# A change to a kernel

A Trainium2 kernel in raw Bass. Each change is traced through the code before it is run; then its result is given, and at the end why.

## The inputs

From the reference program:

~~~python
D_MODEL = 1024
BATCH = 1
SEQ = 256
DEPTH = 2
HEAD_DIM = 64
DIL_PAIRS = ((128, 1), (512, 4), (2048, 16))
N_DIL_GROUPS = len(DIL_PAIRS)
DIL_HEADS_PER_GROUP = 4
DIL_HEADS = N_DIL_GROUPS * DIL_HEADS_PER_GROUP
SB_HEADS = 4
DIL_WIDTH = DIL_HEADS * HEAD_DIM
SB_WIDTH = SB_HEADS * HEAD_DIM
DIL_OUT_WIDTH = DIL_HEADS_PER_GROUP * HEAD_DIM
N_BRANCHES = 2
IN_COLS = 3 * DIL_WIDTH + 3 * SB_WIDTH + N_BRANCHES * D_MODEL
D_FF = 2816
CONV_WIDTH = 3
ROPE_THETA = 500000.0
ROPE_DIM = HEAD_DIM // 4
Q_BLOCK = 128
NORM_EPS = 1e-5
MAX_POS_OFFSET = 4096
MASK_VALUE = -1e30
DEPTH_2 = 1
D_MIX = D_MODEL
GDN_WIDTH = D_MIX // 2
GDN_HEAD_DIM = 128
GDN_HEADS = GDN_WIDTH // GDN_HEAD_DIM
GDN_CHUNK = 64
LRU_WIDTH = D_MIX - GDN_WIDTH
LRU_BLOCKS = 8
LRU_BLOCK_DIM = LRU_WIDTH // LRU_BLOCKS
LRU_C = 8.0
CONV_WIDTH_2 = 4
D_FF_2 = 4 * D_MODEL
EPS = 1e-6
SPLIT_SIZES = (3 * GDN_WIDTH, GDN_WIDTH, GDN_HEADS, GDN_HEADS, LRU_WIDTH, LRU_WIDTH)
IN_COLS_2 = sum(SPLIT_SIZES)
def setup_inputs(seed=0):
    out = dict(first_inputs(seed))
    for name, value in second_inputs(seed + 1).items():
        if name != "x":
            out[name + "_2"] = value
    return out
def setup_inputs(seed=0):
    import zlib
    import numpy as np
    out = dict(_drawn_inputs(seed))
    spreads = {}
    factors = {'conv_b': 3.338,
     'norm_mix_w_2': 3.584,
     'gdn_norm_w_2': 18.183,
     'lru_conv_b_2': 10.263,
     'lru_gate_a_b_2': 200.0,
     'lru_gate_x_b_2': 64.0,
     'norm_mlp_w_2': 11.406,
     'final_norm_w_2': 21.888}
    for name, (base, spread) in spreads.items():
        noise = np.random.default_rng([zlib.crc32(name.encode()), seed]).standard_normal(out[name].shape)
        drawn = base * np.exp(spread * noise) if base else spread * noise
        out[name] = __import__('jax').numpy.asarray(drawn.astype(out[name].dtype))
    for name, factor in factors.items():
        out[name] = (out[name] * factor).astype(out[name].dtype)
    return out
~~~

## The kernel

This version passes the check below. Parts that the changes do not touch are left out, as marked.

~~~python
from contextlib import ExitStack
import numpy as np
import concourse.bass as bass
from concourse import mybir
F32 = mybir.dt.float32
F32R = mybir.dt.float32r
I32 = mybir.dt.int32
ACT = mybir.ActivationFunctionType
ALU = mybir.AluOpType
P = 128
T = 256
NB = T // P
D = 1024
KD = D // P
DEPTH = 2
# ... lines 16 to 25 left out
FF_TILES = FF // P
# ... lines 27 to 30 left out
GH = 4
# ... lines 32 to 62 left out
SLAB = 2048
RING = 3
BANK_SC, BANK_T, BANK_O = 3, 5, 7
Y_ORDER = ((0, 0), (0, 1), (1, 0), (1, 1))
Y_BANKS = (BANK_SC, BANK_SC + 1, BANK_T + 1, BANK_O)
# ... lines 68 to 82 left out
    for base in (0, HEAD):
# ... lines 84 to 145 left out
def lru_blocks(a):
    out = np.zeros((P, 2, LT, P), np.float32)
    for n, name in enumerate(("lru_gate_a_w_2", "lru_gate_x_w_2")):
# ... lines 149 to 151 left out
    return np.reshape(out, (P, -1))
class Slab:
    def __init__(self, n, stage, src, chunks, cols, index):
# ... lines 155 to 160 stand in the diff
        self.stages = {}
        self.readers = []
        self.kinds = []
        self.counts = {}
        self.firsts = 0
        for l in range(DEPTH):
# ... lines 167 to 179 left out
            for half, (f0, n) in enumerate(PARTS1):
                for j in range(n // 2):
                    c = (f0 + 2 * j) * P
                    self.add((l, "up", half), w["w_up"][l][:, c:c + 256], "fa")
                    self.add((l, "up", half), w["w_up"][l][:, FF + c:FF + c + 256], "fb")
# ... lines 185 to 195 left out
        for half, r in (("lru", GH * P), ("gdn", 0)):
            for c in range(4):
                self.add((2, "out", half), w["w_out_2"][0][r:r + LT * P, 256 * c:256 * c + 256], "xs")
        for half, (f0, n) in enumerate(PARTS2):
            for j in range(n // 2):
                c = (f0 + 2 * j) * P
                self.add((2, "up", half), w["w_ff1_2"][0][:, c:c + 256], "f2")
# ... lines 203 to 205 left out
            for p in range(n // 2):
                r = (f0 + 2 * p) * P
                self.add((2, "down", half), w["w_ff2_2"][0][r:r + 2 * P, :], None)
                self.slabs[-1].freed = ("y_piece", p + 1)
        self.place()
        lows = {"split_lo": 0, "pool_lo": 0}
        for s in self.slabs:
            if s.tiles:
                s.freed = ("main_tile", s.tiles[-1] + 1)
            s.raw = s.n < RAWS
            if s.raw:
# ... lines 217 to 223 stand in the diff
        index = len(self.stages.setdefault(stage, []))
        s = Slab(len(self.slabs), stage, src, rows // P, cols, index)
        s.kind = kind
        self.slabs.append(s)
        self.stages[stage].append(s)
# ... lines 229 to 231 left out
    def down(self, stage, src, f0, n):
        for c in range(4):
            for piece in range(2):
                r = (f0 + piece * n // 2) * P
                self.add(stage, src[r:r + n // 2 * P, 256 * c:256 * c + 256], None)
# ... lines 237 to 247 left out
    def place(self):
        self.banks, self.at = [], []
        room = 0
        for t, kind in enumerate(self.kinds):
# ... lines 252 to 265 left out
class Count:
    def __init__(self):
        self.covered, self.taken, self.sent = {}, {}, {}
    def due(self, name, value):
        fresh = value > self.covered.get(name, 0)
        if fresh:
            self.covered[name] = value
        return fresh
# ... lines 274 to 279 left out
SEMS = [
    "load_consts", "load_rest", "load_params", "load_x0", "load_x1", "load_x2", "load_x3", "load_pos", "load_rows", "load_lru", "stored",
    "slab_in0", "slab_in1", "slab_in2",
    "split_hi", "split_lo", "pool_lo", "main_tile", "first_piece",
    "x_turned", "x_tile", "square", "sq_added", "xg_full", "xg_hi", "xg_lo", "stat_sum", "var", "rs_guess", "rstd", "rtok_sum", "rtok",
# ... lines 285 to 289 left out
    "a_tile", "a_tap", "a_conv", "a_silu", "a_scaled", "h_tile", "r_tile", "r_square",
    "c_tile", "c_tap", "c_conv", "c_silu", "b_rows", "b_turned", "ba_tile", "lg_tile", "z_tile", "z_silu",
    "d_cum", "d_rows", "d_sum", "d_spread", "d_turned", "d_kk", "d_x0", "d_ax", "d_x", "d_xt", "d_new", "d_state", "d_pred",
    "d_out", "e_beta", "e_rate", "e_shift", "e_log", "e_decay", "e_cum", "e_last", "e_edec", "e_ecum", "e_erow",
# ... lines 294 to 300 stand in the diff
    plan = Plan(w)
    with ExitStack() as ctx:
        S = {n: ctx.enter_context(nc.semaphore(n)) for n in SEMS}
        def sb(name, cols, dt=F32):
            return ctx.enter_context(nc.sbuf_tensor("sb_" + name, [P, cols], dt))[:, :]
        raw = sb("raw", SLOTS * SLAB)
        w_hi = sb("w_hi", SLOTS * SLAB, F32R)
        w_lo = sb("w_lo", SLOTS * SLAB, F32R)
        xt = sb("xt", KD * T)
        xg_hi = sb("xg_hi", KD * T, F32R)
# ... lines 311 to 321 left out
        psum = ctx.enter_context(nc.psum_tensor("psum", [P, 8, 512], F32))
# ... lines 323 to 336 left out
        def tl(buf, i, n=T):
            return buf[:, i * n:(i + 1) * n]
# ... lines 339 to 362 left out
        AT, XT, MM = (tl(mats, i, 1024) for i in range(3))
# ... lines 364 to 371 left out
        gain_rows, y_out = scratch[:, 0:D], scratch[:, D:3 * D]
# ... lines 373 to 396 left out
        def hid_parts(first=0):
            return lambda i: (hid_hi(first + i), hid_lo(first + i))
        def by_chunk(buf, s):
            return part(buf, s).rearrange("p (k c) -> p k c", k=s.chunks)
# ... lines 401 to 416 left out
        Y_VAR, Y_GUESS, Y_TMP, Y_RS = (sm(4 + NB * i, NB) for i in range(4))
# ... lines 418 to 445 left out
        HALVES = (slice(0, HALF), slice(HALF, P))
# ... lines 447 to 454 left out
        def _(eng):
            q = Count()
            eng.dma_start(cst[:, 0:EARLY], consts_d[:, 0:EARLY]).then_inc(S["load_consts"], 16)
            for s in plan.slabs:
                if s.n >= SLOTS:
                    name, value = plan.slabs[s.n - SLOTS].low
                    if q.due(name, value):
                        eng.wait_ge(S[name], value)
                eng.dma_start(by_chunk(raw, s), s.src.rearrange("(k p) c -> p k c", p=P))\
                    .then_inc(S[f"slab_in{s.n % SLOTS}"], 16)
                if s.n == 0:
                    eng.dma_start(par, params_d).then_inc(S["load_params"], 16)
                    for n in range(4):
                        cols = slice(n * 2 * P, (n + 1) * 2 * P)
                        eng.dma_start(x_in.rearrange("p (b d) -> p b d", b=NB)[:, :, cols],
                                      w["x"][0].rearrange("(b p) d -> p b d", p=P)[:, :, cols]).then_inc(S[f"load_x{n}"], 16)
                if s.n == 2:
                    eng.dma_start(COS.bitcast(I32), w["positions"].to_broadcast([P, T])).then_inc(S["load_pos"], 16)
                    eng.dma_start(cst[:, EARLY:], consts_d[:, EARLY:]).then_inc(S["load_rest"], 16)
                if s.stage == (2, "in") and s.index == 3:
                    if q.due("q_tile", 12 * DEPTH):
                        eng.wait_ge(S["q_tile"], 12 * DEPTH)
                    eng.dma_start(l_w, lru_d).then_inc(S["load_lru"], 16)
                if s.stage == (2, "up", 0) and s.index == 3:
                    if q.due("x_tile", KD + 24 * DEPTH + 2 * KD):
                        eng.wait_ge(S["x_tile"], KD + 24 * DEPTH + 2 * KD)
                    if q.due("hid_lo", LO_BEFORE_MLP):
                        eng.wait_ge(S["hid_lo"], LO_BEFORE_MLP)
# ... lines 483 to 490 stand in the diff
        @block.tensor
        def _(pe):
            q = Count()
            def mul(ps, lhsT, rhs, start=True, stop=True):
                return nc.tensor.matmul(ps, lhsT, rhs, start=start, stop=stop, skip_group_check=True)
            def sides(s, t, j):
                c = slice(j * P, j * P + P)
                ps = main_bank(t)[0:s.cols, :] if s.kind == "ba" else main_bank(t)
                return ps, c, lambda a: by_parity(a)[:, j, :] if s.kind == "vd" else a[:, c]
# ... lines 500 to 509 stand in the diff
            def high_tile(s, t, j, act, base, k0=0, first=True, middle=None, chunks=None):
                chunks = chunks or range(s.chunks)
                bank, half = plan.at[t]
                if first and chunks[0] == 0 and half == 0 and bank >= RING:
                    for before in plan.banks[bank - RING]:
                        for name, value in plan.readers[before]:
                            if q.due(name, value):
                                pe.wait_ge(S[name], value)
                if q.due("split_hi", s.n + 1 - RAWS):
                    pe.wait_ge(S["split_hi"], s.n + 1 - RAWS)
                hi = by_chunk(w_hi, s)
                ps, c, mine = sides(s, t, j)
                for k in chunks:
                    if q.due(act[1], base + k0 + k + 1):
                        pe.wait_ge(S[act[1]], base + k0 + k + 1)
                    if middle and k == 3 * s.chunks // 4:
                        middle()
                    starts = first and k == 0
                    if plan.kinds[t] in plan.WIDE:
                        mul(whole_bank(t), hi[:, k, c], hid_pair(act[2] + k0 + k), starts, False)
                        continue
                    ah, al = act[0](k0 + k)
                    if s.kind in ("v", "vd"):
                        mul(ps, mine(ah), hi[:, k, :], starts and half == 0, False)
                        mul(ps, mine(al), hi[:, k, :], False, False)
                    else:
                        w = hi[:, k, :] if s.kind == "ba" else hi[:, k, c]
                        mul(ps, w, ah, starts and half == 0, False)
                        mul(ps, w, al, False, False)
# ... lines 539 to 544 stand in the diff
                ps, c, mine = sides(s, t, j)
                for k in chunks:
                    ends = last and k == s.chunks - 1
                    if plan.kinds[t] in plan.WIDE:
                        mm = mul(ps, lo[:, k, c], hid_hi(act[2] + k0 + k), False, ends)
                        continue
                    ah, al = act[0](k0 + k)
                    if s.kind in ("v", "vd"):
                        mm = mul(ps, mine(ah), lo[:, k, :], False, ends)
                    else:
                        mm = mul(ps, lo[:, k, :] if s.kind == "ba" else lo[:, k, c], ah, False, ends)
                if last and chunks[-1] == s.chunks - 1:
                    mm.then_inc(S["main_tile"], 1)
                return mm
            def slab_two(s, act, base, between, amid=lambda i: None):
                for j, t in enumerate(s.tiles):
                    main_tile(s, t, j, act, base, middle=lambda: amid(2 * s.index + j))
                    between(2 * s.index + j)
            def down(stage, base, n):
                for s in plan.stages[stage]:
                    last = s.index % 2 == 1
                    tiles = s.tiles if last else plan.slabs[s.n + 1].tiles
                    for j, t in enumerate(tiles):
                        mm = main_tile(s, t, j, hid, base, 0 if not last else n // 2, not last, last)
                    if not last:
                        mm.then_inc(S["first_piece"], 1)
            def stat(two=False):
                kinds = 2 if two else 1
                pe.wait_ge(S["sq_added"], q.next("sq_added", (KD - 1) * kinds))
                for n in range(kinds):
                    mul(psum[:, BANK_T + n, 0:T], C("ones"), SUMS[n]).then_inc(S["stat_sum"], 1)
# ... lines 576 to 586 left out
            hid = (hid_parts(), "hid_lo", 0)
            xg_base = hid_base = 0
# ... lines 589 to 616 left out
            for l in range(DEPTH):
# ... lines 618 to 681 left out
                def dil_c(pu):
# ... lines 683 to 686 left out
                    if q.due("hid_lo", hid_base + 2):
                        pe.wait_ge(S["hid_lo"], hid_base + 2)
                    h0, qb = units(2 * pu)
                    c = T * (h0 // 2) + qb * P
                    for i, (g, kb) in enumerate(dil_blocks(qb)):
# ... lines 692 to 697 left out
                for s in plan.stages[(l, "in")]:
# ... lines 699 to 713 left out
                    def between(i):
                        if i == (0 if l else 2):
                            stat()
                        if i == (3 if l else 5):
                            token_factor(2 * l + 1, True)
                    if s.raw:
                        for j in range(2):
                            between(2 * s.index + j)
                    elif s.index == (0 if l else 1):
                        opening(s, xg, xg_base, between)
                    else:
                        slab_two(s, xg, xg_base, between)
# ... lines 726 to 728 left out
                for kind, m in PROJ_ORDER:
                    if kind == "pa":
                        main_tile(sa, sa.tiles[m], m, (hid_parts(10), "hid_lo", 10), hid_base + 2)
                    else:
# ... lines 733 to 739 stand in the diff
                for half, (f0, n) in enumerate(PARTS1):
                    for s in plan.stages[(l, "up", half)]:
                        if half or s.index:
                            slab_two(s, xg, xg_base, lambda i: None)
                        else:
                            opening(s, xg, xg_base, lambda i: None if i else stat())
                    down((l, "down", half), hid_base, n)
                    hid_base += n
# ... lines 748 to 773 left out
            def norm_sums(first, src, read):
                if q.due(*read):
                    pe.wait_ge(S[read[0]], read[1])
                for c in range(4):
                    if q.due("e_square", first + c + 1):
                        pe.wait_ge(S["e_square"], first + c + 1)
                    mul(psum[0:8, BANK_O, 0:T], C("pick", 7 - c, 15 - c), tl(src, c), c == 0, c == 3)\
                        .then_inc(S["d_sum"], 1)
            def spread(bank, rows):
                for n, c in enumerate(rows):
# ... lines 784 to 905 left out
            def spread_out():
                if q.due("e_rs", 1):
                    pe.wait_ge(S["e_rs"], 1)
                spread(BANK_SC, (0, 1))
# ... lines 910 to 915 stand in the diff
                        if i == 18:
                            turn_x(5)
                            level_ax(6)
# ... lines 919 to 922 left out
                        level_x(i // 3 * 2 - 6)
                    if i == 13:
                        norm_sums(0, sq, ("e_kdec", 1))
# ... lines 926 to 933 stand in the diff
                        decay_rows()
                    if i == 7:
                        products_k()
# ... lines 937 to 965 left out
                if s.kind == "ba":
                    for chunks in (range(0, KD - 3), range(KD - 3, KD)):
                        main_tile(s, s.tiles[0], 0, xg, xg_base, chunks=chunks)
                    between(0)
                else:
                    slab_two(s, xg, xg_base, between, amid)
            xg_base += KD
            def residual():
                if q.due("x_tile", X_TOTAL):
                    pe.wait_ge(S["x_tile"], X_TOTAL)
                for n, (b, half) in enumerate(Y_ORDER):
                    for i in range(4):
                        nc.tensor.matmul(psum[:, Y_BANKS[n], i * P:i * P + P], tl(xt, 4 * half + i)[:, b * P:b * P + P],
                                         C("ident"), start=i == 0, stop=False, is_transpose=True, skip_group_check=True)
            def by_token(s, b):
                name, value = s.low
                if q.due(name, value):
                    pe.wait_ge(S[name], value)
                hi, lo = by_chunk(w_hi, s), by_chunk(w_lo, s)
                tokens = slice(b * P, b * P + P)
                for half in range(2):
                    c = slice(512 * half, 512 * half + 512)
                    ps = psum[:, Y_BANKS[NB * b + half], :]
                    for k in range(2):
                        i = 2 * s.index + k
                        if q.due("hid_lo", hid_base + i + 1):
                            pe.wait_ge(S["hid_lo"], hid_base + i + 1)
# ... lines 993 to 996 left out
                    if ends:
                        mm.then_inc(S["y_sum"], 1)
# ... lines 999 to 1010 left out
            for half, (f0, n) in enumerate(PARTS2):
                def between(i):
# ... lines 1013 to 1016 left out
                for s in plan.stages[(2, "up", half)]:
                    if half or s.index:
                        slab_two(s, xg, xg_base, between)
                    else:
                        opening(s, xg, xg_base, between)
                if half < LAST:
                    down((2, "down", half), hid_base, n)
                    hid_base += n
            pieces = plan.stages[(2, "down", LAST)]
            for s in pieces[:-2]:
                for b in range(NB):
                    mm = by_token(s, b)
                mm.then_inc(S["y_piece"], 1)
# ... lines 1030 to 1033 left out
        def _(act):
# ... lines 1035 to 1038 left out
            def f(out_, in_, func, **kw):
                return nc.scalar.activation(out_, in_, func, **kw)
            def split(n):
# ... lines 1042 to 1044 left out
                assert not s.raw
                if q.due(f"slab_in{n % SLOTS}", 16 * (n // SLOTS + 1)):
                    act.wait_ge(S[f"slab_in{n % SLOTS}"], 16 * (n // SLOTS + 1))
                if n >= SLOTS:
                    name, value = plan.slabs[n - SLOTS].freed
                    if q.due(name, value):
                        act.wait_ge(S[name], value)
                f(part(w_hi, s), part(raw, s), ACT.Copy).then_inc(S["split_hi"], 1)
# ... lines 1053 to 1057 left out
            def square_room(m, kinds=1, n=0):
# ... lines 1059 to 1065 left out
                        q.next("sq_added", adds)
                        q.next("stat_sum", sums)
                if m >= 2:
                    if q.due("sq_added", q.taken["sq_added"] - adds + kinds * (max(m - 2, 1) - 1) + n + 1):
# ... lines 1070 to 1080 stand in the diff
                f(GUESS, VAR, ACT.Ln).then_inc(S["act_step"], q.one("act_step"))
                act.wait_ge(S["act_step"], q.sent["act_step"])
                f(GUESS, GUESS, ACT.Exp, scale=-0.5).then_inc(S["rs_guess"], 1)
            def hid_high(i, src):
                f(hid_hi(i), src, ACT.Copy).then_inc(S["hid_hi"], 1)
            def first_square(m):
                f(tl(sq, m % 4), tl(xt, m), ACT.Square).then_inc(S["square"], 1)
# ... lines 1088 to 1090 left out
            for m in range(KD):
                if q.due("x_tile", m + 1):
                    act.wait_ge(S["x_tile"], m + 1)
                f(tl(xg_full, m), tl(xt, m), ACT.Copy, scale=col("norm_mix0", m)).then_inc(S["xg_full"], q.one("xg_full"))
# ... lines 1095 to 1099 left out
                for i in range(2 * m - 10, 2 * m - 8 if m < KD - 1 else KD):
                    if i >= 0:
                        act.wait_ge(S["xg_full"], i + 1)
                        f(tl(xg_hi, i), tl(xg_full, i), ACT.Copy).then_inc(S["xg_hi"], 1)
# ... lines 1104 to 1110 left out
            for l in range(DEPTH):
                guess()
                slabs = plan.stages[(l, "in")]
                for s in slabs:
                    tick = s.index - TICK0
                    def sb_tick(h):
# ... lines 1117 to 1123 left out
                        f(log, log, ACT.Exp, scale=-1.0).then_inc(S["act_step"], q.one("act_step"))
# ... lines 1125 to 1130 left out
                    def dil_turned(u):
                        if q.due("dil_turned", 8 * l + u + 1):
                            act.wait_ge(S["dil_turned"], 8 * l + u + 1)
                        f(pT_of(u), psum[:, BANK_T + u % 2, :], ACT.Copy).then_inc(S["dil_pT"], 1)
# ... lines 1135 to 1139 left out
                    def take(s):
                        if s.kind in ("v", "vd"):
                            first = 0 if s.kind == "v" else NB
                            for j, t in enumerate(s.tiles):
# ... lines 1144 to 1148 left out
                                f(tl(v_tok, j, 1024)[:, v0:v0 + T], main_bank(t), ACT.Copy,
                                  scale=rtok[:, first + j:first + j + 1]).then_inc(S["v_tile"], 1)
# ... lines 1151 to 1169 left out
                    if tick <= 0:
                        take(s)
                        split(s.n + SLOTS)
                        if l == 0 and s.index == 1:
# ... lines 1174 to 1176 left out
                            f(COS, SINR, ACT.Sin, scale=0.5).then_inc(S["sine"], 1)
# ... lines 1178 to 1184 left out
                for i in range(2):
                    f(by_parity(hid_hi(10 + i)), parted(tl(psum[:, BANK_O, :], i)), ACT.Copy).then_inc(S["hid_hi"], 1)
# ... lines 1187 to 1206 left out
                for half, (f0, n) in enumerate(PARTS1):
                    for s in plan.stages[(l, "up", half)]:
# ... lines 1209 to 1211 left out
                        for j in range(2):
                            i = f0 + s.index // 2 * 2 + j
                            r = i % 4
                            if s.kind == "fa":
# ... lines 1216 to 1218 left out
                                f(tl(y_conv, r), tl(AB, r, T + 2)[:, 2:], ACT.Identity,
                                         scale=col(f"conv_w{l}", 2 * FF_TILES + i), bias=col(f"conv_b{l}", i))\
# ... lines 1221 to 1251 left out
            def soft_log(dst, src):
                f(dst, src, ACT.Abs).then_inc(S["act_step"], q.one("act_step"))
                act.wait_ge(S["act_step"], q.sent["act_step"])
                f(dst, dst, ACT.Exp, scale=-1.0).then_inc(S["act_step"], q.one("act_step"))
# ... lines 1256 to 1262 left out
            def row_guess():
# ... lines 1264 to 1266 left out
                f(N_GUESS, N_GUESS, ACT.Exp, scale=-0.5).then_inc(S["e_guess"], 1)
# ... lines 1268 to 1275 left out
            def v_token(b):
# ... lines 1277 to 1280 left out
                for h in range(GH):
                    ins = f(tl(v_tk, GH * b + h, P), psum[:, BANK_O, h * P:h * P + P], ACT.Copy,
                            scale=k_norm[:, GH * b + h:GH * b + h + 1])
                ins.then_inc(S["e_vtok"], 1)
            def new_values(b, dst):
# ... lines 1286 to 1289 left out
                for h in range(GH):
                    ins = f(tl(dst, h, P), psum[:, BANK_SC, h * P:h * P + P], ACT.Copy,
                            scale=k_gain[:, GH * b + h:GH * b + h + 1])
                ins.then_inc(S["e_new"], 1)
            def turned_x(lv):
                for b in range(NB):
# ... lines 1296 to 1298 left out
                    whole = heads(tl(XT, b, 512))
                    if lv == LEVELS - 1:
                        f(whole[HALVES[0], :, HALVES[1]], turned_[HALVES[0]], ACT.Copy).then_inc(S["e_xt"], 1)
                    elif lv == LEVELS - 2:
                        f(whole[HALVES[0], :, HALVES[0]], turned_[HALVES[0]], ACT.Copy)
                        f(whole[HALVES[1], :, HALVES[1]], turned_[HALVES[1]], ACT.Copy).then_inc(S["e_xt"], 1)
                    else:
                        f(tl(XC, b), psum[:, pair(b)[1], 0:T], ACT.Copy).then_inc(S["e_xt"], 1)
# ... lines 1307 to 1320 left out
            for s in plan.stages[(2, "in")]:
# ... lines 1322 to 1326 left out
                if n == 1:
                    if q.due("ba_tile", 1):
                        act.wait_ge(S["ba_tile"], 1)
                    f(beta.rearrange("p (b c) -> p b c", b=NB), ba_v[:, :, 0:4], ACT.Exp, scale=-1.0).then_inc(S["e_beta"], 1)
# ... lines 1331 to 1353 left out
                    f(GUESS, GUESS, ACT.Exp, scale=-0.5).then_inc(S["rs_guess"], 1)
# ... lines 1355 to 1362 left out
                if n == 4:
                    for b in range(NB):
                        if q.due("d_x0", b + 1):
                            act.wait_ge(S["d_x0"], b + 1)
                        f(tl(XX, b), psum[:, pair(b)[0], 0:T], ACT.Copy).then_inc(S["e_x"], 1)
# ... lines 1368 to 1370 left out
                if n == 5:
# ... lines 1372 to 1376 left out
                    f(k_guess, k_guess, ACT.Exp, scale=-0.5).then_inc(S["e_kguess"], 1)
# ... lines 1378 to 1409 left out
                if n == 10:
# ... lines 1411 to 1417 left out
                    for t in range(LT):
                        f(l_a[t], tl(l_r, t), ACT.Exp, scale=l_rate[:, t:t + 1]).then_inc(S["l_decay"], q.one("l_decay"))
                    if q.due("d_state", 1):
                        act.wait_ge(S["d_state"], 1)
                    f(state, psum[:, BANK_SC + 1, :], ACT.Copy).then_inc(S["e_state"], 1)
                    if q.due("d_xt", last_level):
                        act.wait_ge(S["d_xt"], last_level)
                    for t in range(LT):
                        f(tl(l_t, t), tl(l_r, t), ACT.Tanh, scale=l_rate[:, t:t + 1]).then_inc(S["l_tanh"], q.one("l_tanh"))
# ... lines 1427 to 1431 left out
                if n == 11:
# ... lines 1433 to 1441 left out
                    f(l_scan, l_scan, ACT.Tanh, scale=GELU_C).then_inc(S["l_gelu"], 1)
                    if q.due("l_minus", 1):
                        act.wait_ge(S["l_minus"], 1)
                    f(l_t, l_t, ACT.Sqrt, scale=-1.0).then_inc(S["l_root"], 1)
# ... lines 1446 to 1477 left out
            for half, (f0, n) in enumerate(PARTS2):
                for s in plan.stages[(2, "up", half)]:
# ... lines 1480 to 1490 left out
            for b in range(NB):
                for half in range(2):
                    act.wait_ge(S["y_sum"], NB * b + half + 1)
                    f(tl(sq, half, 512), psum[:, Y_BANKS[NB * b + half], :], ACT.Square, scale=D ** -0.5,
                      accum_out=Y_SUM[half][:, b:b + 1]).then_inc(S["y_square"], 1)
                act.wait_ge(S["y_var"], b + 1)
# ... lines 1497 to 1502 stand in the diff
            v = nc.vector
            def stt(out_, a, scalar, b, op0, op1):
                return v.scalar_tensor_tensor(out=out_, in0=a, scalar=scalar, in1=b, op0=op0, op1=op1)
            def split(n):
                if n >= len(plan.slabs) or plan.slabs[n].low[0] != "split_lo":
                    return
# ... lines 1509 to 1514 stand in the diff
                dve.wait_ge(S["xg_hi"], q.next("xg_hi"))
                stt(tl(xg_lo, m), tl(xt, m), gain(m), tl(xg_hi, m).bitcast(F32), ALU.mult, ALU.subtract)\
                    .then_inc(S["xg_lo"], 1)
            def x_add(m, t):
                if q.due("main_tile", paired(t)):
                    dve.wait_ge(S["main_tile"], paired(t))
                if plan.kinds[t] == "xs":
                    v.tensor_tensor(tl(xt, m), tl(xt, m), main_bank(t), ALU.add).then_inc(S["x_tile"], 1)
                    return
                bank = whole_bank(t)
                v.tensor_tensor(tl(xt, m), tl(xt, m), bank[:, 0:T], ALU.add).then_inc(S["dve_step"], q.one("dve_step"))
                dve.wait_ge(S["dve_step"], q.sent["dve_step"])
                v.tensor_tensor(tl(xt, m), tl(xt, m), bank[:, T:2 * T], ALU.add).then_inc(S["x_tile"], 1)
            def x_stage(slabs, gain, ahead=2, x_first=False):
                for s in slabs:
                    for j, t in enumerate(s.tiles):
                        m = t - first_tile(slabs)
                        x_add(m, t)
                        if gain and len(slabs) == 4 and s is slabs[2] and j and not x_first:
                            split(slabs[1].n + SLOTS)
                        if gain and m:
                            x_low(m - 1, gain)
                    if not gain:
                        split(s.n + SLOTS)
                    elif s is slabs[-1]:
                        x_low(KD - 1, gain)
# ... lines 1541 to 1543 left out
                        if ahead == 2:
# ... lines 1545 to 1549 left out
            def newton(var, guess_, tmp, dst, signal):
                v.tensor_tensor(tmp, guess_, guess_, ALU.mult).then_inc(S["dve_step"], q.one("dve_step"))
                dve.wait_ge(S["dve_step"], q.sent["dve_step"])
                stt(tmp, tmp, -0.5, var, ALU.mult, ALU.mult).then_inc(S["dve_step"], q.one("dve_step"))
                dve.wait_ge(S["dve_step"], q.sent["dve_step"])
                stt(dst, tmp, 1.5, guess_, ALU.add, ALU.mult).then_inc(S[signal], q.one(signal))
# ... lines 1556 to 1570 left out
            def hid_low(i, src):
                dve.wait_ge(S["hid_hi"], q.next("hid_hi"))
                v.tensor_tensor(hid_lo(i), src, hid_hi(i).bitcast(F32), ALU.subtract).then_inc(S["hid_lo"], 1)
            def angles():
# ... lines 1575 to 1585 left out
                v.tensor_scalar(SIN, SIN, ROUND, None, ALU.subtract).then_inc(S["dve_step"], q.one("dve_step"))
                dve.wait_ge(S["dve_step"], q.sent["dve_step"])
                for c in TWO_PI:
                    stt(COSR, SIN, -c, COSR, ALU.mult, ALU.add).then_inc(S["dve_step"], q.one("dve_step"))
# ... lines 1590 to 1605 left out
            for m in range(KD):
                if q.due("x_turned", m + 1):
                    dve.wait_ge(S["x_turned"], m + 1)
                v.tensor_copy(tl(xt, m), turned(m)).then_inc(S["x_tile"], 1)
                if 4 <= m < 7:
                    add_square(m - 3)
            for m in range(KD):
                dve.wait_ge(S["xg_hi"], q.next("xg_hi"))
                v.tensor_tensor(tl(xg_lo, m), tl(xg_full, m), tl(xg_hi, m).bitcast(F32), ALU.subtract).then_inc(S["xg_lo"], 1)
# ... lines 1615 to 1623 left out
            for l in range(DEPTH):
# ... lines 1625 to 1717 left out
                for i in range(2):
                    dve.wait_ge(S["hid_hi"], q.next("hid_hi"))
                    v.tensor_tensor(by_parity(hid_lo(10 + i)), parted(tl(psum[:, BANK_O, :], i)),
                                    by_parity(hid_hi(10 + i).bitcast(F32)), ALU.subtract).then_inc(S["hid_lo"], 1)
# ... lines 1722 to 1747 left out
                for half, (f0, n) in enumerate(PARTS1):
                    for s in plan.stages[(l, "up", half)]:
                        ahead = s.kind == "fb" and s.index < n - 1
# ... lines 1751 to 1786 left out
                    gain = None
                    if last:
                        gain = (lambda m: col(f"norm_mix{l + 1}", m)) if l < DEPTH - 1 else (lambda m: gfg2[:, m:m + 1])
# ... lines 1790 to 1798 left out
            stt(VAR, psum[:, BANK_T + 1, 0:T], 1.0 / D, TMP, ALU.mult, ALU.add).then_inc(S["var"], q.one("var"))
# ... lines 1800 to 1845 left out
            def row_var():
# ... lines 1847 to 1849 left out
                stt(N_VAR, psum[0:8, BANK_O, 0:T], 1.0 / P, N_VAR, ALU.mult, ALU.add).then_inc(S["e_var"], 1)
# ... lines 1851 to 1853 left out
            def key_gain():
# ... lines 1855 to 1866 left out
                stt(k_gain, beta, 1.0, k_norm2, ALU.add, ALU.mult).then_inc(S["dve_step"], q.one("dve_step"))
# ... lines 1868 to 1876 left out
            def log_decay():
                if q.due("e_log", 1):
                    dve.wait_ge(S["e_log"], 1)
                stt(decay, shift, 0.0, logs, ALU.max, ALU.add).then_inc(S["dve_step"], q.one("dve_step"))
# ... lines 1881 to 1894 left out
            def differences():
# ... lines 1896 to 1901 left out
                v.tensor_tensor(edec.unsqueeze(2), heads(psum[:, pair(0)[1], :])[:, :, P - 1:P], cum[:, 0:4].unsqueeze(2),
                                ALU.subtract).then_inc(S["e_last"], 1)
# ... lines 1904 to 1935 left out
            def level_mask(lv):
                for b in range(NB):
                    dve.wait_ge(S["d_ax"], q.next("d_ax"))
                    if q.due("e_masked", NB):
                        dve.wait_ge(S["e_masked"], NB)
                    if lv == LEVELS - 1:
                        v.tensor_scalar(kept(b)[HALVES[1], :], psum[HALVES[1], pair(b)[0], 0:T], -1.0, None, ALU.mult)\
                            .then_inc(S["e_mm"], 1)
                        continue
                    v.tensor_tensor(heads(kept(b)[:, 0:P], 32), heads(psum[:, pair(b)[0], 0:P], 32),
                                    C(f"neg_level{lv}").unsqueeze(1).to_broadcast([P, GH, 32]), ALU.mult)\
                        .then_inc(S["e_mm"], 1)
# ... lines 1948 to 1997 left out
            def one_minus():
                if q.due("l_square", LT):
                    dve.wait_ge(S["l_square"], LT)
                stt(l_t, l_r, 1.0, l_t, ALU.add, ALU.mult).then_inc(S["l_minus"], 1)
            def unit_out():
                if q.due("l_gelu", 1):
                    dve.wait_ge(S["l_gelu"], 1)
                stt(l_scan, l_scan, 1.0, lru_g, ALU.add, ALU.mult).then_inc(S["dve_step"], q.one("dve_step"))
# ... lines 2006 to 2012 left out
                for t in range(LT + 2):
# ... lines 2014 to 2016 left out
                    if 1 <= t <= LT:
                        dve.wait_ge(S["dve_step"], scanned + t)
                        stt(tl(l_scan, t - 1), tl(l_scan, t - 1), 0.5, tl(l_r, t - 1), ALU.mult, ALU.mult)\
# ... lines 2020 to 2024 left out
            for s in slabs:
# ... lines 2026 to 2039 left out
                if n == 4:
                    convolve(slabs[3])
                    level_mask(1)
                    split(slabs[3].n + SLOTS)
                    continue
                if n == 5:
# ... lines 2046 to 2050 left out
                    level_mask(2)
# ... lines 2052 to 2054 left out
                    level_add(2)
                    query_eps()
                    split(slabs[4].n + SLOTS)
                if n == 7:
# ... lines 2059 to 2068 stand in the diff
                    second_rest()
                    split(slabs[10].n + SLOTS)
                    one_minus()
                    gelu_cubic()
# ... lines 2073 to 2091 left out
                if n == 6:
                    level_mask(3)
# ... lines 2094 to 2100 left out
                    newton(RSTD2, GUESS, TMP, RSTD2, "dve_step")
                    level_add(4)
                    split(slabs[6].n + SLOTS)
                if n == 8:
# ... lines 2105 to 2110 stand in the diff
                    split(s.n + SLOTS)
            slabs = plan.stages[(2, "out", "lru")]
            for s in slabs:
# ... lines 2114 to 2117 left out
                if n == 0:
# ... lines 2119 to 2123 left out
                    for h in range(GH):
                        stt(tl(z_t, h), psum[:, BANK_T + h // 2, (h % 2) * T:(h % 2) * T + T], col("gdn_norm"), tl(z_t, h),
# ... lines 2126 to 2142 left out
            for half, (f0, n) in enumerate(PARTS2):
                for s in plan.stages[(2, "up", half)]:
                    for j, t in enumerate(s.tiles):
# ... lines 2146 to 2150 left out
                        stt(tl(y_conv, i % 4), main_bank(t), 0.0, RSTD, ALU.max, ALU.mult)\
# ... lines 2152 to 2158 left out
            for s in plan.stages[(2, "down", LAST)]:
                split(s.n + SLOTS)
            if q.due("load_rows", 16):
# ... lines 2162 to 2176 stand in the diff
            g = nc.gpsimd
            def split(stage, first=0, end=None):
                for s in plan.stages[stage][first:end]:
                    if s.low[0] == "pool_lo":
                        if q.due("split_hi", s.n + 1 - RAWS):
                            pool.wait_ge(S["split_hi"], s.n + 1 - RAWS)
                        g.tensor_tensor(part(w_lo, s), part(raw, s), part(w_hi, s).bitcast(F32), ALU.subtract)\
# ... lines 2184 to 2200 left out
            for l in range(DEPTH):
# ... lines 2202 to 2221 left out
                split((l, "up", 0))
# ... lines 2223 to 2269 left out
~~~

## The check

Each version is built for the chip and then run in the instruction-level simulator with its race detector on. The run must end, and the outputs must be finite and agree with the reference within bounds. A version can fail by a data race, a semaphore race, a deadlock, NaN or inf, wrong values, a read of memory that it has not written, or a refusal by the build. The simulator fills memory that was never written with NaN and refuses most reads of bytes that still belong to an earlier tile. The race detector takes semaphore waits and drains, with what follows from them, as order. Queue order serves between TensorE's matmuls and transposes, except in the row-tile case below; on another engine it does not order a compute instruction's write after an earlier compute instruction's read, whatever the distance. It also counts as data races, when nothing orders them, two engines on one PSUM bank and 32-partition quadrant, reads included; two matmuls from different row tiles of one tiling mode into one bank and quadrant; and two Pool instructions in which different Q7 cores both read or both write the same 16 partitions, the cores being counted from each operand's start partition. A wait on an engine's compute instruction covers its earlier compute instructions. Most reads of SBUF or PSUM bytes last written under another tensor's name are refused, padding included.

## Change 1, to the kernel above

~~~diff
--- before.py
+++ after.py
@@ -155,6 +155,7 @@
         self.n, self.stage, self.src, self.chunks, self.cols, self.index = n, stage, src, chunks, cols, index
         self.tiles = []
         self.freed = None
+        self.halved = False
 class Plan:
     def __init__(self, w):
         self.slabs = []
@@ -217,7 +218,8 @@
                 s.low = s.freed
                 continue
             name = "pool_lo" if s.index in POOL_SLABS.get(s.stage, ()) else "split_lo"
-            lows[name] += 1
+            s.halved = s.stage == (2, "up", 0) and s.index == 0
+            lows[name] += 1 + s.halved
             s.low = (name, lows[name])
     def add(self, stage, src, kind):
         rows, cols = src.shape
@@ -294,7 +296,7 @@
     "e_diff", "e_exp", "e_masked", "e_ksum", "e_kvar", "e_kguess", "e_nk", "e_gain", "e_square", "e_qeps", "e_var", "e_guess", "e_rs", "e_vtok", "e_kdec", "e_r", "e_qdec",
     "e_at", "e_xt0", "e_x", "e_mm", "e_xt", "e_new", "e_state", "e_og", "e_h",
     "l_log", "l_rate", "l_logits", "l_gates", "l_square", "l_gsquare", "l_gated", "l_decay", "l_tanh", "l_minus", "l_root", "l_cubic", "l_gelu", "l_h",
-    "y_piece", "y_sum", "y_square", "y_var", "y_guess", "y_rs", "y_tile",
+    "y_piece", "y_sum", "y_square", "y_var", "y_guess", "y_rs", "y_gained", "y_tile", "y_late",
     "dve_step", "act_step", "pool_step",
 ]
 def build(nc, w, consts_d, params_d, lru_d, out):
@@ -483,8 +485,8 @@
                     eng.dma_start(gain_rows, w["final_norm_w_2"].unsqueeze(0).to_broadcast([P, D]))\
                         .then_inc(S["load_rows"], 16)
             for n, (b, half) in enumerate(Y_ORDER):
-                if q.due("y_tile", n + 1):
-                    eng.wait_ge(S["y_tile"], n + 1)
+                name = "y_late" if half else "y_tile"
+                eng.wait_ge(S[name], b + 1)
                 eng.dma_start(out[0, b * P:(b + 1) * P, half * 512:(half + 1) * 512],
                               tl(y_out, n, 512)).then_inc(S["stored"], 16)
             eng.wait_ge(S["stored"], 16 * len(Y_ORDER))
@@ -500,10 +502,16 @@
             def main_tile(s, t, j, act, base, k0=0, first=True, last=True, middle=None, chunks=None):
                 high_tile(s, t, j, act, base, k0, first, middle, chunks)
                 return low_tile(s, t, j, act, k0, last, chunks)
-            def opening(s, act, base, between):
-                for chunks in (range(0, KD - 3), range(KD - 3, KD)):
+            def opening(s, act, base, between, ahead=False):
+                first, rest = range(0, KD - 3), range(KD - 3, KD)
+                for chunks in (first, rest):
                     for j, t in enumerate(s.tiles):
                         high_tile(s, t, j, act, base, chunks=chunks)
+                    if ahead:
+                        for j, t in enumerate(s.tiles):
+                            low_tile(s, t, j, act, chunks=chunks)
+                if ahead:
+                    return
                 for j, t in enumerate(s.tiles):
                     low_tile(s, t, j, act)
                     between(2 * s.index + j)
@@ -539,6 +547,8 @@
             def low_tile(s, t, j, act, k0=0, last=True, chunks=None):
                 chunks = chunks or range(s.chunks)
                 name, value = s.low
+                if s.halved and j == 0:
+                    value -= 1
                 if q.due(name, value):
                     pe.wait_ge(S[name], value)
                 lo = by_chunk(w_lo, s)
@@ -733,7 +743,7 @@
                         main_tile(sbr, sbr.tiles[m], m, (hid_parts(8), "hid_lo", 8), hid_base)
                 hid_base += 4
                 so = plan.stages[(l, "out")]
-                opening(so[0], hid, hid_base, lambda i: None)
+                opening(so[0], hid, hid_base, lambda i: None, ahead=True)
                 for s in so[1:]:
                     slab_two(s, hid, hid_base, lambda i: None)
                 hid_base += KD
@@ -910,6 +920,8 @@
                 spread(BANK_SC + 1, (2, 3)).then_inc(S["d_spread"], 1)
             for s in plan.stages[(2, "in")]:
                 def amid(i):
+                    if i == 2:
+                        stat(True)
                     if i == 10:
                         first_x(1)
                     if i in (12, 15, 18):
@@ -926,8 +938,6 @@
                     if i == 19:
                         level_x(6)
                 def between(i):
-                    if i == 0:
-                        stat(True)
                     if i == 3:
                         turn_b()
                     if i == 4:
@@ -1070,11 +1080,14 @@
                         act.wait_ge(S["sq_added"], q.taken["sq_added"] - adds + kinds * (max(m - 2, 1) - 1) + n + 1)
             def prep(m, gain, square_gain=None):
                 act.wait_ge(S["x_tile"], q.next("x_tile"))
+                if square_gain:
+                    f(tl(xg_hi, m), tl(xt, m), ACT.Copy, scale=gain(m)).then_inc(S["xg_hi"], 1)
                 for n in range(2 if square_gain else 1):
                     square_room(m, 2 if square_gain else 1, n)
                     kw = {} if n == 0 else {"scale": square_gain(m)}
                     f(tl(sq, 2 * n + m % 2), tl(xt, m), ACT.Square, **kw).then_inc(S["square"], 1)
-                f(tl(xg_hi, m), tl(xt, m), ACT.Copy, scale=gain(m)).then_inc(S["xg_hi"], 1)
+                if not square_gain:
+                    f(tl(xg_hi, m), tl(xt, m), ACT.Copy, scale=gain(m)).then_inc(S["xg_hi"], 1)
             def guess():
                 act.preload_act_table_set(LOGEXP)
                 act.wait_ge(S["var"], q.next("var"))
@@ -1497,6 +1510,10 @@
                 f(Y_GUESS[:, b:b + 1], Y_VAR[:, b:b + 1], ACT.Ln).then_inc(S["act_step"], q.one("act_step"))
                 act.wait_ge(S["act_step"], q.sent["act_step"])
                 f(Y_GUESS[:, b:b + 1], Y_GUESS[:, b:b + 1], ACT.Exp, scale=-0.5).then_inc(S["y_guess"], 1)
+                act.wait_ge(S["y_gained"], NB * b + NB)
+                act.wait_ge(S["y_rs"], b + 1)
+                f(tl(y_out, NB * b + 1, 512), tl(y_out, NB * b + 1, 512), ACT.Copy, scale=Y_RS[:, b:b + 1])\
+                    .then_inc(S["y_late"], 1)
         @block.vector
         def _(dve):
             q = Count()
@@ -1509,6 +1526,13 @@
                 s = plan.slabs[n]
                 if q.due("split_hi", n + 1 - RAWS):
                     dve.wait_ge(S["split_hi"], n + 1 - RAWS)
+                if s.halved:
+                    hi, lo, whole = by_chunk(w_hi, s), by_chunk(w_lo, s), by_chunk(raw, s)
+                    for j in range(2):
+                        c = slice(j * P, j * P + P)
+                        v.tensor_tensor(lo[:, :, c], whole[:, :, c], hi[:, :, c].bitcast(F32), ALU.subtract)\
+                            .then_inc(S["split_lo"], 1)
+                    return
                 v.tensor_tensor(part(w_lo, s), part(raw, s), part(w_hi, s).bitcast(F32), ALU.subtract)\
                     .then_inc(S["split_lo"], 1)
             def x_low(m, gain):
@@ -2059,10 +2083,7 @@
                     attend(1)
                     level_mask(4)
                     decayed_q()
-                if n == 8:
-                    level_mask(5)
                 if n == 9:
-                    level_mask(6)
                     unit_rate()
                     level_add(6)
                 if n == 11:
@@ -2105,6 +2126,8 @@
                     level_add(5)
                 if s.kind in ("conv", "lconv"):
                     convolve(s)
+                if n in (7, 8):
+                    level_mask(n - 2)
                 if n in (9, 10):
                     final_gain(4 * (n - 9), 4)
                 if n != 10:
@@ -2162,15 +2185,19 @@
                 dve.wait_ge(S["load_rows"], 16)
             for b in range(NB):
                 one = slice(b, b + 1)
+                for half in range(2):
+                    n = NB * b + half
+                    dve.wait_ge(S["y_sum"], n + 1)
+                    v.tensor_tensor(tl(y_out, n, 512), psum[:, Y_BANKS[n], :], tl(gain_rows, half, 512), ALU.mult)\
+                        .then_inc(S["y_gained"], 1)
                 dve.wait_ge(S["y_square"], NB * b + NB)
                 stt(Y_VAR[:, one], Y_SUM[0][:, one], EPS2, Y_SUM[1][:, one], ALU.add, ALU.add).then_inc(S["y_var"], 1)
                 dve.wait_ge(S["y_guess"], b + 1)
                 newton(Y_VAR[:, one], Y_GUESS[:, one], Y_TMP[:, one], Y_RS[:, one], "y_rs")
                 dve.wait_ge(S["y_rs"], q.sent["y_rs"])
-                for half in range(2):
-                    n = NB * b + half
-                    stt(tl(y_out, n, 512), psum[:, Y_BANKS[n], :], Y_RS[:, one], tl(gain_rows, half, 512),
-                        ALU.mult, ALU.mult).then_inc(S["y_tile"], 1)
+                n = NB * b
+                dve.wait_ge(S["y_gained"], n + 1)
+                v.tensor_scalar(tl(y_out, n, 512), tl(y_out, n, 512), Y_RS[:, one], None, ALU.mult).then_inc(S["y_tile"], 1)
         @block.gpsimd
         def _(pool):
             q = Count()
~~~

### Trace

1. The diff, hunk by hunk.
- `Slab.halved`, `Plan`: slab (2,"up",0) index 0 takes two counts of its low semaphore; `s.low` holds the second.
- `SEMS`: adds `y_gained`, `y_late`.
- Store loop: half 0 waits `y_tile` b+1, half 1 waits `y_late` b+1.
- `opening`: new `ahead` mode, low tiles per chunk range; used for `so[0]` of (l,"out").
- `low_tile`: for the halved slab, j=0 waits value-1.
- `stat(True)` moves from `between(0)` to `amid(2)`; banks BANK_T, BANK_T+1, `sq_added`, `stat_sum`.
- `prep`: with `square_gain`, the `xg_hi` copy goes before the squares.
- ScalarE tail: scales `y_out` tile NB*b+1 in place, raises `y_late`.
- VectorE `split`: two half-width subtracts for the halved slab, each raising `split_lo`.
- `level_mask(5)`, `level_mask(6)` move to the end of trips n=7, 8.
- VectorE tail: reads `psum[:, Y_BANKS[n], :]` right after `y_sum`, raises `y_gained`; scales tile NB*b later.

2. Halved slab counts. Let the `split_lo` count before it be L. Then `s.low` = ("split_lo", L+2), and later slabs shift by one. VectorE raises the semaphore twice, at j=0 (columns 0:128 of every chunk) and j=1 (columns 128:256). Is the PE wait for j=0 enough? `low_tile` with j=0 waits L+1 and reads `lo[:, k, c]` with c = 0:128, which the first subtract wrote. With j=1 it waits L+2. The DMA refill of `raw` waits `plan.slabs[s.n - SLOTS].low` = L+2, after both reads of `raw`. The slab is 1024 x 256, so `by_chunk` gives 8 chunks of 256 columns and both slices fit. `POOL_SLABS` is left out; if this slab belonged to the Pool engine, the Pool `split` would raise one count only. That is not decided by the printed lines.

3. `opening` with `ahead=True`, KD=8: first = 0..4, rest = 5..7. Trip one: high for tiles j=0,1 over chunks 0..4, then low for both over 0..4. `ends = last and k == s.chunks - 1` is false for k ≤ 4, and `chunks[-1] == s.chunks - 1` is false, so `main_tile` is not raised. Trip two: high 5..7 with `starts` false, then low 5..7, and `main_tile` rises once per tile, j=0 then j=1, as before. Do the low matmuls find their activations? They read `hid_hi` of chunks already waited for in `high_tile` through `act[1]`. The first matmul of each bank stays the k=0 high one, so the start flags keep their order. The skipped `between` is `lambda i: None`. The wait on `s.low` comes earlier, after chunk 4; its producer needs only `split_hi` by the printed `split`, though its place in the VectorE or Pool queue is left out.

4. `stat(True)` at `amid(2)`. `slab_two` calls `amid(2 * s.index + j)`, so i=2 is slab index 1, j=0, at k = 3*8//4 = 6. The "ba" slab calls only `between(0)`, the old site. The two matmuls write banks 5 and 6, later than before and ahead of `turn_b` at `between(3)`. The readers of those banks and the bodies of `turn_b` and the variance step are mostly left out, so the order against later users of banks 5 and 6 is not settled here.

5. `prep`. `act.wait_ge(S["x_tile"], ...)` still precedes the copy, so the read of `xt` is ordered. The write to `xg_hi` tile m now comes before the `square_room` waits. Earlier PE reads of `xg_hi` belong to the up stage; `x_tile` comes from `x_add`, which waits `main_tile` of a later down tile, and a wait on a PE instruction covers earlier ones. That closes the write-after-read. Counts of `xg_hi` stay one per m.

6. `level_mask`. It waits `d_ax` by `q.next`, so call order matters: 4 at the top of n=7, 5 at the end of n=7, 6 at the end of n=8; the sequence is kept. `level_add(4)` and `level_add(5)` stand before the new site in their trips, if the left-out condition around `level_add(4)` is n == 7. No fault shows in the printed lines.

7. Output tail, semaphores. `Y_BANKS` = (3, 4, 6, 7). PE raises `y_sum` 1..4. VectorE for b=0: waits `y_sum` 1, multiplies bank 3 into tile 0, `y_gained`=1; waits `y_sum` 2, bank 4 into tile 1, `y_gained`=2; waits `y_square` 2, raises `y_var` 1; waits `y_guess` 1; `newton` raises `y_rs` 1; waits `y_gained` 1, scales tile 0, `y_tile`=1. ScalarE after `y_guess` 1 waits `y_gained` 2 and `y_rs` 1, scales tile 1, `y_late`=1. For b=1 the values are `y_sum` 3, 4, `y_gained` 3, 4, `y_square` 4, `y_rs` 2, `y_tile` 2, `y_late` 2. Is there a cycle? ScalarE's squares for b=1 follow its wait on `y_rs` 1, which VectorE raises before it waits `y_square` 4. No cycle forms. The stores wait (y_tile,1), (y_late,1), (y_tile,2), (y_late,2), matching tiles 0..3. The SBUF accesses to `y_out` are all ordered, and the value is psum x gain x rs as before. Operands: one PSUM input on VectorE, an fp32 pointer scale on ScalarE; both legal.

8. Output tail, PSUM banks. ScalarE runs `act.wait_ge(S["y_sum"], NB * b + half + 1)` and then `f(tl(sq, half, 512), psum[:, Y_BANKS[NB * b + half], :], ACT.Square, ...)`. VectorE now runs `dve.wait_ge(S["y_sum"], n + 1)` and then `v.tensor_tensor(tl(y_out, n, 512), psum[:, Y_BANKS[n], :], ...)`. For n=0 both read bank 3, all 128 partitions, released by the same increment `y_sum`=1. Does anything order them? In the passing code VectorE's read came after `dve.wait_ge(S["y_square"], NB * b + NB)`. Now that wait stands after both reads. From the `split` calls of the last down stage to its read of bank 3, VectorE waits only on `load_rows`, `split_hi` and `y_sum`; `split_hi` comes from ScalarE copies issued before the Square, so it does not cover it. ScalarE before its Square waits only on `y_sum`; its wait on `y_gained` 2 comes after both Squares of b=0. Bank 4 at n=1 is the same case.

9. For b=1, bank 6: ScalarE's Square follows waits `y_gained` 2 and `y_rs` 1, which cover VectorE's work up to b=0 only. VectorE's read of bank 6 follows `y_square` 2, which covers the b=0 Squares only. Banks 6 and 7 are unordered too. The Trainium skill, page "PSUM — Partial Sum Buffer", states that a ScalarE read and a VectorE read on one bank and quadrant collide, and the check counts two engines on one bank and quadrant as a data race, reads included.

10. Weighing. The unordered pair of reads on bank 3, repeated on banks 4, 6 and 7, has no wait between them on any schedule, so it is certain once the run reaches the tail. The earlier places, the moved `stat(True)`, the moved masks and the earlier low wait in `opening`, depend on left-out lines and show no fault in what is printed; they rank below. The version is forecast to fail by a PSUM bank race between ScalarE's Square and VectorE's new gain multiply, first at bank 3.

Verdict before the run: it fails with a data race (chance of passing: 3 in 100).

### Result

The version failed with a data race.

~~~text
PsumBankConflict: PSUM bank conflict (core 0): Activation READ(psum) and the earlier DVE READ(psum) both use PSUM bank 3, partitions 0-31, and nothing orders them: the earlier instruction is DVE instruction #1182 and engine Activation is only synchronized with DVE instructions through #1181.
Prior Instruction I-13351 : DVE TensorTensor wait:S[y_sum]>=1 out=[dt.float32@sb_scratch_set+1024:[[14976, 128], [1, 512]]] in=[dt.float32@psum_set+1536:[[4096, 128], [1, 512]], dt.float32@sb_scratch_set:[[14976, 128], [1, 512]]] op=AluOpType.mult  update:S[y_gained]++1
Current Instruction I-10978 : ACT Activation wait:S[y_sum]>=1 out=[dt.float32@sb_sq_set:[[1024, 128], [1, 512]], dt.float32@sb_small_set:[[144, 128], [1, 1]]] in=[dt.float32@psum_set+1536:[[4096, 128], [1, 512]], 0, 0.03125, 0] func=ActivationFunctionType.Square  update:S[y_square]++1
~~~

## Trying a fix

Step 8 found this: DVE #1182, I-13351, and Square I-10978 both read bank 3 after `y_sum`>=1, while Activation is synchronized only through #1181. A repair must order each pair; waiting for `y_square` n + 1 also cures step 9's banks and keeps the early gain multiply.

~~~diff
--- before.py
+++ after.py
@@ -2188,5 +2188,5 @@
                 for half in range(2):
                     n = NB * b + half
-                    dve.wait_ge(S["y_sum"], n + 1)
+                    dve.wait_ge(S["y_square"], n + 1)
                     v.tensor_tensor(tl(y_out, n, 512), psum[:, Y_BANKS[n], :], tl(gain_rows, half, 512), ALU.mult)\
                         .then_inc(S["y_gained"], 1)
~~~

Square number n + 1 raises `y_square` to n + 1 after its own `y_sum` wait, so the multiply follows both the matmuls and the Square on banks 3, 4, 6 and 7. ScalarE issues both Squares of b before waiting on `y_gained`, so no cycle forms. The later `y_square` wait becomes redundant. The remaining risk is a hidden fault in the last stores or in values, which looks small because the counts match. Chance of passing: 93 in 100.

The patched version passed the check.

The pass confirms that the `y_square` n + 1 wait orders the two readers on all four banks; the patched version was not run on a chip. It cures the fault and keeps the gain multiply ahead of `newton`. It gives up the overlap of each multiply with the Square of its own bank. Half 1's multiply now waits for the `y_square` count that its read waited for before the change, so only half 0's PSUM read waits for an earlier `y_square` count, though both reads now come ahead of `newton`.

## Why change 1 failed

The check counts two engines on one PSUM bank and quadrant as a race, reads included, and a wait of both readers on the matmul's semaphore orders neither against the other. Before the change, VectorE's read came after `dve.wait_ge(S["y_square"], NB * b + NB)`, which put it behind both Squares of the block.

A chip could be harmed if the two reads overlap in time (not run): the Trainium skill, page "PSUM — Partial Sum Buffer", states that overlapping ScalarE and VectorE reads of one bank and quadrant raise `PSUM_COLLISION` and mostly return wrong data.

The trace in hindsight. Step 8 decided it, and the message names its first pair. Step 9's races on banks 6 and 7, and step 8's on bank 4, are not shown by the message, which reports bank 3 alone; the patched version puts a `y_square` wait before each of those reads. Steps 2, 3, 4 and 6 rested on left-out lines, as did step 8's list of earlier waits. The patched version leaves the hunks of steps 2 to 6 as they were and passed, so the check found no fault in them.

To carry over. When an engine's access to a PSUM bank is moved, list the other engines that read or write the same 32-partition quadrants of that bank, and check that a wait, or a chain of waits, still orders each pair. Waiting on the same producer's semaphore does not order two readers against each other.
